# A change to a kernel

A Trainium2 kernel in raw Bass. Each change is traced through the code before it is run; then its result is given, and at the end why.

## The inputs

From the reference program:

~~~python
D_MODEL = 2048
BATCH = 1
SEQ = 256
DEPTH = 1
GRID_W = 64
CTX_LEN = 256
N_MIXERS = 2
S5_GROUP = 16
S5_GROUPS = D_MODEL // S5_GROUP
S5_STATE = 64
S5_DT_MIN = 0.001
S5_DT_MAX = 0.1
HG_HEADS = 16
HG_DK = D_MODEL // HG_HEADS
HG_DV = D_MODEL // HG_HEADS
HG_CHUNK = 32
MLP_HIDDEN = 4 * D_MODEL
NORM_EPS = 1e-6
DEPTH_2 = 2
CONV_DIM = D_MODEL // 2
CONV_GROUPS = 8
CONV_GROUP_DIM = CONV_DIM // CONV_GROUPS
CONV_WIDTH = 31
CONV_PAD = (CONV_WIDTH - 1) // 2
SGU_DIM = D_MODEL // 2
SGU_HEADS = 8
SGU_HEAD_DIM = SGU_DIM // SGU_HEADS
CHUNK = 128
IN_DIM = 2 * CONV_DIM + 2 * SGU_DIM
MIX_DIM = CONV_DIM + SGU_DIM
FNET_GROUPS = 8
FNET_GROUP_DIM = D_MODEL // FNET_GROUPS
D_FF = ((8 * D_MODEL + 3 * 256 - 1) // (3 * 256)) * 256
N_EVEN = (DEPTH_2 + 1) // 2
N_ODD = DEPTH_2 // 2
RMS_EPS = 1e-6
LN_EPS = 1e-5
_first_inputs = second_inputs
_narrow_inputs = second_inputs
_drawn_inputs = setup_inputs
def setup_inputs(seed=0):
    out = dict(first_inputs(seed))
    for name, value in second_inputs(seed + 1).items():
        if name != "x":
            out[name + "_2"] = value
    return out
def setup_inputs(seed=0):
    import zlib
    import numpy as np
    out = dict(_drawn_inputs(seed))
    spreads = {}
    factors = {}
    for name, (base, spread) in spreads.items():
        noise = np.random.default_rng([zlib.crc32(name.encode()), seed]).standard_normal(out[name].shape)
        drawn = base * np.exp(spread * noise) if base else spread * noise
        out[name] = __import__('jax').numpy.asarray(drawn.astype(out[name].dtype))
    for name, factor in factors.items():
        out[name] = (out[name] * factor).astype(out[name].dtype)
    return out
~~~

## The kernel

This version passes the check below. Parts that the changes do not touch are left out, as marked.

~~~python
from contextlib import ExitStack
import numpy as np
import concourse.bass as bass
from concourse import mybir
F32 = mybir.dt.float32
F32R = mybir.dt.float32r
I32 = mybir.dt.int32
ALU = mybir.AluOpType
ACT = mybir.ActivationFunctionType
AX = mybir.AxisListType
P = 128
D = 2048
KT = D // P
TOK = 256
# ... lines 15 to 21 left out
UK, UN = 4, 512
# ... lines 23 to 28 left out
def dft_tables():
# ... lines 30 to 35 left out
    sign = -np.ones((P, 1))
# ... lines 37 to 65 left out
def two_layer_kernel(nc, a, out):
    ctx = ExitStack()
    with ctx:
# ... lines 69 to 86 left out
        ident, ones = consts[:, 0:P], consts[:, P:2 * P]
# ... lines 88 to 180 left out
        QZ = 8 * KB
# ... lines 182 to 184 left out
        W_CONV, PAD = 31, 15
        CONV_POOL = 2
        pad_w = TOK + 2 * PAD
        conv_in = Region(y_at, y_at + 16 * KB)("conv_in", [P, 8, pad_w])
        conv_sq = Region(y_at, y_at + QZ)("conv_sq", [P, 8, TOK])
# ... lines 190 to 195 left out
        acc = ctx.enter_context(nc.psum_tensor("acc", [P, 8, 512], F32))
        ps = [acc[:, i, :] for i in range(8)]
# ... lines 198 to 236 left out
        prep, dve_step, mod_step, pool_prep, pool_step = (
            sem(n) for n in ("prep", "dve_step", "mod_step", "pool_prep", "pool_step"))
# ... lines 239 to 276 left out
        (hi_ready, lo_ready, pe_unit, x_turned, folded, gate_act, h_ready, hid_hi, hid_ready, y_added, y_zero, x_rows_in,
         x_rows_tr, coef_ready, xin_hi, xin_ready, y_sq, y_sum, y_ms, y_root, y_rs, y_normed, x_new, x_sq, x_sum,
         x_ms, x_root, x_rs, xn_ready, xn_shifted, pad_zero, conv_in_ready, conv_in2_ready, conv_dve,
         conv_pool, conv_mul, conv_mean, conv_centred, conv_sqd, conv_var, conv_ms, conv_root, conv_rs, conv_bc, conv_normed,
         conv_out, v_mean, v_mu, v_centred, v_sqd, v_var, v_ms, v_root, v_rs, v_scaled, v_out, v_tr,
         v_sb, sgu_in, ws_tr, ws_sb, mixed, gated, dft_in, f1_done, f1_sb, f2_done, f_hi, f_lo, f_odd, f_even, final_tr, final_sb,
         x_red, y_red, tail_red, scaled, out_done) = (sem(n) for n in """
            hi_ready lo_ready pe_unit x_turned folded gate_act h_ready hid_hi hid_ready y_added y_zero x_rows_in x_rows_tr
            coef_ready xin_hi xin_ready y_sq y_sum y_ms y_root y_rs y_normed x_new x_sq x_sum x_ms x_root x_rs
            xn_ready xn_shifted pad_zero conv_in_ready conv_in2_ready conv_dve conv_pool conv_mul conv_mean
            conv_centred conv_sqd conv_var conv_ms conv_root conv_rs conv_bc conv_normed conv_out v_mean v_mu
# ... lines 288 to 330 left out
                    block_(32 * q + (4 * i + MLP[0]), w_in, q * (4 * UN) + i * UN)
                with sp.Fori(0, 4) as i:
                    block_(32 * q + (4 * i + (MLP[0] + 16)), w_out, i * UN, q * 4)
            with sp.Fori(0, 2) as i:
                block_(8 * i + AB_IN[0], w_ab_in, i * UN)
                block_(8 * i + (AB_IN[0] + 4), w_ab_in, i * UN + D // 2)
            with sp.Fori(0, 4) as i:
                block_(4 * i + (AB_IN[0] + 16), w_ab_in, i * UN + D)
            sp.wait_ge(conv_in_ready, 1)
            sp.wait_ge(conv_in2_ready, 1)
            sp.dma_start(sgub[:, :], a["sgu_b_2"][0]).then_inc(sgu_in, 16)
            sp.dma_start(wsr[:, :, :], a["sgu_w_2"][0].rearrange("h p q -> p h q")).then_inc(sgu_in, 16)
            for i in range(4):
                for k in range(4):
                    unit(AB_OUT[0] + 4 * i + k, k, w_ab_out, MIX_ORDER[k], i * UN)
            def ffn(l, base):
                with sp.Fori(0, FULL) as q:
                    with sp.Fori(0, 4) as i:
                        block_(48 * q + (8 * i + base), w_gate[l], q * (4 * UN) + i * UN)
                        block_(48 * q + (8 * i + (base + 4)), w_up[l], q * (4 * UN) + i * UN)
                    with sp.Fori(0, 4) as i:
                        block_(48 * q + (4 * i + (base + 32)), w_down[l], i * UN, q * 4)
                b2 = base + 48 * FULL
                with sp.Fori(0, REST) as i:
                    block_(8 * i + b2, w_gate[l], i * UN + FULL * 4 * UN)
                    block_(8 * i + (b2 + 4), w_up[l], i * UN + FULL * 4 * UN)
                b3 = b2 + 8 * REST
                for v in range(4 * REST):
                    unit(b3 + v, v % SLOTS, w_down[l], 4 * FULL + v % REST, v // REST * UN)
            ffn(0, FFN0[0])
            block_(FNET[0], w_fnet, 0)
            sp.wait_ge(x_rs, 3)
            sp.dma_start(dft[:, :], a["c_dft"]).then_inc(dft_in, 16)
            with sp.Fori(1, 4) as i:
                block_(4 * i + FNET[0], w_fnet, i * UN)
            ffn(1, FFN1[0])
            for t in range(4):
                dh, th = divmod(t, 2)
                sp.wait_ge(final_sb, t + 1)
                sp.dma_start(out[0, th * P:(th + 1) * P, dh * (D // 2):(dh + 1) * (D // 2)],
                             out_rows[:, t, :]).then_inc(out_done, 16)
            sp.wait_ge(out_done, 64)
        def GEMM_PE(pe):
            def block_(u, blk, half, operand, ready=None, units=4, slot0=0, between=None, after=1, order=None, narrow=False):
                if not isinstance(blk, int):
                    pe.wait_ge(folded, blk + (-1))
                elif blk > 1:
                    pe.wait_ge(folded, blk - 1)
                for k in range(units):
                    slot = (slot0 + k) % SLOTS
                    if ready is not None:
                        ready(k)
                    pe.wait_ge(lo_ready, u + (k + 1))
                    for q in range(UK):
                        for n in range(NT):
                            w = slice(q * UN + n * P, q * UN + (n + 1) * P)
                            bank, kt = ps[4 * half + n], UK * (order[k] if order else k) + q
                            first, last = k + q == 0, k == units - 1 and q == UK - 1
                            if narrow:
                                pe.matmul(bank[:, 0:TOK], w_hi[:, slot, w], operand[:, kt, 0:TOK], start=first, stop=False)
                                pe.matmul(bank[:, 0:TOK], w_hi[:, slot, w], operand[:, kt, TOK:2 * TOK], start=False, stop=False)
                            else:
                                pe.matmul(bank, w_hi[:, slot, w], operand[:, kt, :], start=first, stop=False)
                            ins = pe.matmul(bank[:, 0:TOK], w_lo[:, slot, w], operand[:, kt, 0:TOK], start=False, stop=last)
                    ins.then_inc(pe_unit, 1)
                    if between is not None and k == after:
                        between()
            def xin_from(base):
# ... lines 399 to 409 stand in the diff
                    ins.then_inc(y_sum, 1)
                if not s.to_xin:
                    pe.wait_ge(tail_red, s.n // 2)
                    pe.matmul(ps[1][:, 0:TOK], ones, conv_tmp[:, 0, :], start=True, stop=False)
                for c in range(0 if s.to_xin else NCK - 1, NCK):
                    pe.wait_ge(x_sq, NCK * s.n + c + 1)
# ... lines 416 to 421 stand in the diff
                for h in range(8):
                    ins = pe.transpose(ps[5 + h // 4][:, h % 4 * P:(h % 4 + 1) * P], wsr[:, h, :], ident)
                ins.then_inc(ws_tr, 1)
# ... lines 425 to 430 stand in the diff
                ins.then_inc(v_var, 1)
                def mixed_to(h, n):
                    return ps[4 + h // 2][:, h % 2 * TOK + n * P:h % 2 * TOK + (n + 1) * P]
                pe.wait_ge(ws_sb, 1)
                pe.wait_ge(v_ms, 1)
                for h in range(8):
# ... lines 437 to 458 stand in the diff
                    ins = pe.matmul(ps[7][0:8, 0:TOK], one_column[k], conv_sq[:, k, :], start=(k == 0), stop=(k == 7))
                ins.then_inc(conv_var, 1)
            def spread_conv_rstd():
                pe.wait_ge(conv_rs, 1)
                for k in range(8):
                    ins = pe.matmul(ps[4 + k // 2][:, k % 2 * TOK:(k % 2 + 1) * TOK], ident[0:8, k:k + 1].broadcast_to([8, P]),
                                    rs[0:8, 1, :], start=True, stop=True)
                    if k % 4 == 3:
                        ins.then_inc(conv_bc, 1)
            def fourier():
                pe.wait_ge(folded, FNET[1])
                pe.wait_ge(dft_in, 16)
                def channels(g):
                    pe.wait_ge(f_even, g // 2 + 1)
                    if g >= 2:
                        pe.wait_ge(f1_sb, g - 1)
                    o = ps[2 * (g % 2)]
                    for dt in range(2):
                        pe.matmul(o[:, 0:HALF], hf[:, 2 * g + dt, 0:P], dft_c[:, dt, :], start=(dt == 0), stop=(dt == 1))
                    for dt in range(2):
                        pe.matmul(o[:, TOK:TOK + HALF], odd[:, 2 * g + dt, :], dft_c[:, 2 + dt, :],
                                  start=(dt == 0), stop=False, skip_group_check=True)
                    for dt in range(2):
                        ins = pe.matmul(o[0:1, TOK:TOK + HALF], hf[:, 2 * g + dt, P:P + 1], dft_c[:, dt, :],
                                        start=False, stop=(dt == 1), skip_group_check=True)
                    ins.then_inc(f1_done, 1)
                def tokens(g):
                    pe.wait_ge(f1_sb, g + 1)
                    if g >= 2:
                        pe.wait_ge(f_lo, g - 1)
                    for k in range(2):
                        o = ps[4 + g % 2][:, k * TOK:(k + 1) * TOK]
                        for t in range(2):
                            ins = pe.matmul(o, tmp[:, g % 2, t, k * P:(k + 1) * P], dft_t[:, t, :], start=(t == 0), stop=(t == 1))
                    ins.then_inc(f2_done, 1)
                channels(0)
                for g in range(1, 8):
                    channels(g)
                    tokens(g - 1)
                tokens(7)
            def ffn(base, n, hid0):
                u0, b0 = base
                def sum_of_squares():
                    pe.wait_ge(x_red, n)
                    for part in range(2):
                        ins = pe.matmul(ps[4][:, 0:TOK], ones, conv_tmp[:, part, :], start=(part == 0), stop=(part == 1))
                    ins.then_inc(x_sum, 1)
                def gate_up(u, blk):
                    block_(u, blk, 0, hid)
                    block_(u + 4, blk + 1, 1, hid)
                def down(q):
                    with pe.Fori(0, 2) as i:
                        for j in range(2):
                            block_(48 * q + (8 * i + (u0 + 32 + 4 * j)), 12 * q + (2 * i + (b0 + 8 + j)), j, xin,
                                   hid_from(4 * q + hid0))
                block_(u0, b0, 0, hid, xin_from(X_SEAM[n]), between=sum_of_squares)
                pe.wait_ge(x_ms, n + 1)
                block_(u0 + 4, b0 + 1, 1, hid)
                with pe.Fori(1, 4) as i:
                    gate_up(8 * i + u0, 2 * i + b0)
                down(0)
                with pe.Fori(1, FULL) as q:
                    with pe.Fori(0, 4) as i:
                        gate_up(48 * q + (8 * i + u0), 12 * q + (2 * i + b0))
                    down(q)
                u1, b1 = u0 + 48 * FULL, b0 + 12 * FULL
                with pe.Fori(0, REST) as i:
                    gate_up(8 * i + u1, 2 * i + b1)
# ... lines 527 to 529 left out
            def transpose_x_rows(b):
# ... lines 531 to 533 left out
                for k in range(8):
                    for t in range(2):
                        o = ps[4 * (1 - b) + k // 2]
                        ins = pe.transpose(o[:, k % 2 * TOK + t * P:k % 2 * TOK + (t + 1) * P],
                                           x_rows[:, t, (8 * b + k) * P:(8 * b + k + 1) * P], ident)
# ... lines 539 to 574 left out
            for t in range(4):
                dh, th = divmod(t, 2)
                for k in range(8):
                    pe.wait_ge(xn_ready, SEAMS[5].xn + 2 * dh + k // 4 + 1)
                    ins = pe.transpose(ps[2 * t + k // 4][:, k % 4 * P:(k % 4 + 1) * P], hf[:, 8 * dh + k, th * P:(th + 1) * P], ident)
# ... lines 580 to 589 left out
        def GEMM_ACT(act):
# ... lines 591 to 599 left out
            def square_y(n, c):
                act.wait_ge(y_added, (Y_MLP, Y_FFN0)[n] - NCK + c + 1)
                act.activation(y_sqs[n][:, CH * c:CH * (c + 1), :], y[:, CH * c:CH * (c + 1), :], ACT.Square).then_inc(y_sq, 1)
# ... lines 603 to 620 left out
            def join_raw(n, grp, blk):
                gain, k0 = RAW_GAIN[n], X_SEAM[n]
                for c in range(NCK):
# ... lines 624 to 628 left out
                    act.activation(y[:, CH * c:CH * (c + 1), :], xr[:, CH * c:CH * (c + 1), :], ACT.Square).then_inc(x_sq, 1)
# ... lines 630 to 635 left out
            def square_x(s, c):
                act.wait_ge(*((x_new, NCK * s.n + c + 1) if s.post else (folded, s.block - NCK + c + 1)))
                act.activation(s.sq[:, CH * c:CH * (c + 1), :], xr[:, CH * c:CH * (c + 1), :], ACT.Square).then_inc(x_sq, 1)
# ... lines 639 to 655 left out
                for c in range(REST - 1):
                    split(g2 + 1 + c)
                    square_x(s, c)
                if s.n != 5:
                    split(g2 + REST, slots=(0,))
                square_x(s, REST - 1)
                if s.n != 5:
                    split(g2 + REST, slots=(1, 2, 3))
            def copy_x(b):
                act.wait_ge(x_rows_tr, b + 1)
                act.activation(xr[:, 8 * b:8 * b + 8, :].rearrange("p k t -> p (k t)"),
                               acc[:, 4 * (1 - b):4 * (1 - b) + 4, :].rearrange("p b n -> p (b n)"), ACT.Copy).then_inc(x_turned, 1)
            act.wait_ge(z_lo, KT)
            act.wait_ge(ada_done, 1)
            for i in range(4):
                for g in (2 * i + 1, 2 * i + 2):
                    split(g, slots=(0, 1) if g < 8 else (0,))
                    if g in (3, 4):
                        copy_x(g - 3)
                    if g < 8:
                        split(g, slots=(2, 3))
                if i < 3:
                    act.wait_ge(folded, 2 * i + 2)
                    act.activation(tmp[:, 1], tmp[:, 1], ACT.Sigmoid).then_inc(gate_act, 1)
            for c in range(NCK - 1):
                square_y(0, c)
            split(8, slots=(1, 2))
            act.wait_ge(pe_unit, 32)
            act.wait_ge(folded, 7)
            act.wait_ge(y_added, 4)
            act.activation(tmp[:, 1], sums[1], ACT.Sigmoid).then_inc(folded, 1)
            split(8, slots=(3,))
            seam(SEAMS[0])
            G = MLP[0] // 4
            def up(q):
                with act.Fori(0, 2) as i:
                    for j in range(2):
                        split(8 * q + (2 * i + (G + 1 + j)))
                        hidden(4 * q + (2 * i + j), 2 * i + j, j, hid)
            with act.Fori(0, MLP_PARTS - 1) as q:
                up(q)
                with act.Fori(0, 4) as i:
                    split(8 * q + (i + (G + 5)))
            up(MLP_PARTS - 1)
            G += 8 * (MLP_PARTS - 1)
            split(G + 5)
            split(G + 6)
            square_y(1, 0)
            split(G + 7)
            square_y(1, 1)
            split(G + 8, slots=(0,))
            square_y(1, 2)
            split(G + 8, slots=(1, 2, 3))
            seam(SEAMS[1])
            G = AB_IN[0] // 4
            for j in range(8):
                split(G + 1 + j)
                if j in (0, 2):
                    continue
                place, func = {1: (8, ACT.Sigmoid), 3: (12, ACT.Sigmoid)}.get(j, (4 * j, ACT.Gelu))
                act.wait_ge(pe_unit, AB_IN[0] + 4 * j + 4)
                act.wait_ge(folded, AB_IN[1] + j)
                act.activation(z[:, place:place + 4, :], sums[j % 2], func).then_inc(folded, 1)
            act.wait_ge(ws_tr, 1)
            act.activation(wst[:, :, :], acc[:, 5:7, :].rearrange("p b (h q) -> p (b h) q", q=P), ACT.Copy).then_inc(ws_sb, 1)
            act.wait_ge(v_centred, 1)
            act.activation(tmp[:, :, :, :].rearrange("p a b t -> p (a b) t"), z[:, 24:32, :], ACT.Square).then_inc(v_sqd, 1)
            act.wait_ge(v_ms, 1)
# ... lines 724 to 734 stand in the diff
                act.wait_ge(conv_normed, c + 1)
                for k in range(CH * c, CH * (c + 1)):
                    ins = act.activation(z[:, k, :], z[:, k, :], ACT.Silu, bias=par[:, cols["cln_b"] + k:cols["cln_b"] + k + 1],
                                         scale=par[:, cols["cln_g"] + k:cols["cln_g"] + k + 1])
                ins.then_inc(conv_out, 1)
                act.wait_ge(conv_out, c + 1)
                act.activation(xin[:, CH * c:CH * (c + 1), 0:TOK], z[:, CH * c:CH * (c + 1), :], ACT.Copy).then_inc(xin_hi, 1)
            join_raw(2, AB_OUT[0] // 4, AB_OUT[1])
            ffn(FFN0, SEAMS[3], HID0)
            seam(SEAMS[3])
            for g in range(9):
                if g < 8:
                    act.wait_ge(f1_done, g + 1)
                    if g >= 2:
                        act.wait_ge(f2_done, g - 1)
                    src, dst = ps[2 * (g % 2)], tmp[:, g % 2, 0:2, :]
                    act.activation(dst[:, :, 0:HALF], src.rearrange("p (a t) -> p a t", a=2)[:, :, 0:HALF], ACT.Copy)
                    act.activation(dst[:, 0, HALF:TOK], src[:, P - 1:0:-1], ACT.Copy)
                    act.activation(dst[:, 1, HALF:TOK], src[:, TOK + P - 1:TOK:-1], ACT.Identity, scale=dft_sign).then_inc(f1_sb, 1)
                if g:
                    act.wait_ge(f2_done, g)
                    act.activation(xin[:, 2 * g - 2:2 * g, 0:TOK], ps[4 + (g - 1) % 2].rearrange("p (k t) -> p k t", k=2), ACT.Copy).then_inc(f_hi, 1)
            join_raw(4, FNET[0] // 4, FNET[1])
            ffn(FFN1, SEAMS[5], HID1)
            seam(SEAMS[5])
            for t in range(4):
                act.wait_ge(final_tr, t + 1)
                act.activation(out_rows[:, t, :], acc[:, 2 * t:2 * t + 2, :].rearrange("p b n -> p (b n)"), ACT.Copy).then_inc(final_sb, 1)
        def GEMM_DVE(dve):
            MUL, ADD, SUB = ALU.mult, ALU.add, ALU.subtract
            def split(grp, slots=range(SLOTS)):
                for slot in slots:
                    dve.wait_ge(hi_ready, 4 * grp + (slot + 1))
                    dve.tensor_tensor(w_lo[:, slot, :], raw[:, slot, :, :].rearrange("p k n -> p (k n)"),
                                      w_hi[:, slot, :].bitcast(F32), SUB).then_inc(lo_ready, 1)
            def fold(units_done, half, dst, done=None):
                dve.wait_ge(pe_unit, units_done)
                dve.tensor_reduce(dst, acc[:, 4 * half:4 * half + 4, :].rearrange("p a (t b) -> p a b t", t=2),
                                  AX.X, ADD).then_inc(folded, 1)
            def copy_sums(units_done, half, dst):
                dve.wait_ge(pe_unit, units_done)
                dve.tensor_copy(dst, sums[half]).then_inc(folded, 1)
            def add_sums(units_done, blk, half, dst):
                dve.wait_ge(pe_unit, units_done)
                dve.wait_ge(folded, blk)
                dve.tensor_tensor(dst, dst, sums[half], ADD).then_inc(folded, 1)
            def chunk(c):
                return slice(CH * c, CH * (c + 1)) if isinstance(c, int) else ds(CH * c, CH)
            def rest(dst, src, k, done):
                return dve.tensor_tensor(dst[:, k, TOK:2 * TOK], src, dst[:, k, 0:TOK].bitcast(F32), SUB).then_inc(done, 1)
            def rsqrt(n, src, part, ms, root, done, width, eps):
                dve.tensor_scalar(rs[:, part, :], src, 1.0 / width, eps, MUL, ADD).then_inc(ms, 1)
                dve.wait_ge(root, n)
                dve.reciprocal(rs[:, part, :], rs[:, part, :]).then_inc(done, 1)
                dve.wait_ge(done, n)
            def reduce_y(n):
                dve.wait_ge(y_sq, NCK * n + NCK - 1)
                dve.tensor_reduce(conv_tmp[:, 0, :], y_sqs[n][:, 0:CH * (NCK - 1), :].rearrange("p k t -> p t k"), AX.X, ADD).then_inc(y_red, 1)
            def seam(s):
                n = s.n
                if s.post:
                    dve.wait_ge(y_sum, n + 1)
                    rsqrt(n + 1, ps[0][:, 0:TOK], 0, y_ms, y_root, y_rs, D, EPS)
                    for c in range(NCK):
                        for k in range(CH * c, CH * (c + 1)):
                            ins = dve.scalar_tensor_tensor(y[:, k, :], y[:, k, :], s.post(k), rs[:, 0, :], MUL, MUL)
                        ins.then_inc(y_normed, 1)
                        dve.wait_ge(y_normed, NCK * n + c + 1)
# ... lines 803 to 955 left out
                add_block(y, 32 * q + (8 * i + (MLP[0] + 20 + 4 * j)), 8 * q + (2 * i + (MLP[1] + 4 + j)), j, 2 * i + j,
                          4 * q + (2 * i + (Y_MLP + j)), 4 * q + 5)
            with dve.Fori(0, MLP_PARTS - 1) as q:
                up(q)
                dve.wait_ge(y_zero, 1)
                with dve.Fori(0, 2) as i:
                    for j in range(2):
                        down(q, i, j)
            up(MLP_PARTS - 1)
            for c in range(NCK - 1):
                down(MLP_PARTS - 1, c // 2, c % 2)
            split(8 * MLP_PARTS + G, (0,))
            reduce_y(1)
            split(8 * MLP_PARTS + G, (1, 2))
            down(MLP_PARTS - 1, 1, 1, ())
            split(8 * MLP_PARTS + G, (3,))
            seam(SEAMS[1])
            G = AB_IN[0] // 4
            def convolve(tiles, first, last):
                if first == 0:
                    for k in tiles:
                        dve.tensor_scalar(z[:, k, :], conv_in[:, k, 0:TOK], par[:, cols["dw_w"] + k:cols["dw_w"] + k + 1],
                                          par[:, cols["dw_b"] + k:cols["dw_b"] + k + 1], MUL, ADD).then_inc(conv_dve, 1)
                    first = 1
                before = (4 - CONV_POOL) * W_CONV if tiles[0] > CONV_POOL else 0
                with dve.Fori(first, last) as w:
                    for n, k in enumerate(tiles):
                        x, c = conv_in[:, k, ds(w, TOK)], par[:, ds(8 * w + (cols["dw_w"] + k), 1)]
                        dve.wait_ge(conv_dve, len(tiles) * w + (before + n + 1 - len(tiles)))
                        dve.scalar_tensor_tensor(z[:, k, :], x, c, z[:, k, :], MUL, ADD).then_inc(conv_dve, 1)
            first_half, second_half = range(CONV_POOL, 4), range(4, 8)
            for j in range(8):
                split(G + 1 + j)
                if j in (0, 2):
                    dve.wait_ge(folded, AB_IN[1] + j)
                    copy_sums(AB_IN[0] + 4 * j + 4, 0, z[:, 4 * (j // 2):4 * (j // 2) + 4, :])
                if j == 2:
                    dve.wait_ge(conv_in_ready, 1)
                    dve.wait_ge(pad_zero, 1)
                    convolve(first_half, 0, 16)
                if j == 3:
                    convolve(first_half, 16, W_CONV)
                if j == 4:
                    dve.wait_ge(folded, AB_IN[1] + 4)
                    dve.tensor_tensor(conv_in[:, 4:8, PAD:PAD + TOK], z[:, 4:8, :], z[:, 12:16, :], MUL).then_inc(conv_in2_ready, 1)
                    dve.wait_ge(conv_in2_ready, 1)
                if j >= 4:
                    convolve(second_half, 7 * (j - 4), min(7 * (j - 3), 24))
            zc, zu, zv = z[:, 0:8, :], z[:, 16:24, :], z[:, 24:32, :]
            flat = "p k t -> p (k t)"
            lower = acc[:, 0:4, :].rearrange("p b n -> p (b n)")
            def wide(v):
                return v.unsqueeze(1).broadcast_to([P, 8, TOK])
            dve.wait_ge(v_mean, 1)
            dve.tensor_scalar(rs[:, 1, :], ps[4][:, 0:TOK], 1.0 / (8 * P), None, MUL).then_inc(v_mu, 1)
            dve.wait_ge(v_mu, 1)
            dve.tensor_tensor(zv, zv, wide(rs[:, 1, :]), SUB).then_inc(v_centred, 1)
            convolve(second_half, 24, 27)
            dve.wait_ge(v_var, 1)
            dve.tensor_scalar(rs[:, 0, :], ps[7][:, 0:TOK], 1.0 / (8 * P), LN_EPS, MUL, ADD).then_inc(v_ms, 1)
            convolve(second_half, 27, 28)
            dve.wait_ge(v_root, 1)
            dve.reciprocal(rs[:, 0, :], rs[:, 0, :]).then_inc(v_rs, 1)
            dve.wait_ge(v_rs, 1)
            dve.tensor_tensor(zv, zv, wide(rs[:, 0, :]), MUL).then_inc(v_scaled, 1)
            dve.wait_ge(v_scaled, 1)
            for k in range(8):
                ins = dve.tensor_scalar(z[:, 24 + k, :], z[:, 24 + k, :], par[:, cols["sln_g"] + k:cols["sln_g"] + k + 1],
# ... lines 1024 to 1035 stand in the diff
            dve.wait_ge(conv_var, 1)
            dve.tensor_scalar(rs[0:8, 1, :], ps[7][0:8, 0:TOK], 1.0 / P, LN_EPS, MUL, ADD).then_inc(conv_ms, 1)
            dve.wait_ge(conv_root, 1)
            dve.reciprocal(rs[0:8, 1, :], rs[0:8, 1, :]).then_inc(conv_rs, 1)
            for c in range(2):
                dve.wait_ge(conv_bc, c + 1)
                dve.tensor_tensor(z[:, CH * c:CH * (c + 1), :].rearrange(flat), z[:, CH * c:CH * (c + 1), :].rearrange(flat),
                                  acc[:, 4 + 2 * c:6 + 2 * c, :].rearrange("p b n -> p (b n)"), MUL).then_inc(conv_normed, 1)
            for c in range(2):
                dve.wait_ge(xin_hi, X_MIX + c + 3)
                rest(xin, z[:, CH * c:CH * (c + 1), :], chunk(c), xin_ready)
            join_raw(2, AB_OUT[0], AB_OUT[1], None)
            ffn(FFN0, SEAMS[3], HID0, 3, Y_FFN0)
            fourier(SEAMS[3])
            dve.wait_ge(f2_done, 8)
            join_raw(4, FNET[0], FNET[1], pcol("fnet_b"))
            ffn(FFN1, SEAMS[5], HID1, 3 + HID1 - HID0, Y_FFN1)
            seam(SEAMS[5])
        def GEMM_POOL(pool):
            yflat = y[:, :, :].rearrange("p k t -> p (k t)")
            pool.wait_ge(x_new, NCK)
            pool.memset(yflat, 0.0).then_inc(y_zero, 1)
            pool.wait_ge(x_new, 2 * NCK)
            pool.memset(conv_in[:, :, 0:PAD], 0.0)
            pool.memset(conv_in[:, :, PAD + TOK:], 0.0).then_inc(pad_zero, 1)
            pool.wait_ge(folded, AB_IN[1] + 2)
            pool.tensor_tensor(conv_in[:, 0:4, PAD:PAD + TOK], z[:, 0:4, :], z[:, 8:12, :], ALU.mult).then_inc(conv_in_ready, 1)
            pool.wait_ge(pad_zero, 1)
            pool.wait_ge(conv_in_ready, 1)
            step = 0
            for w in range(W_CONV):
                for k in range(CONV_POOL):
                    x, c = conv_in[:, k, w:w + TOK], par[:, cols["dw_w"] + 8 * w + k:cols["dw_w"] + 8 * w + k + 1]
                    if w == 0:
                        pool.tensor_scalar(z[:, k, :], x, c, par[:, cols["dw_b"] + k:cols["dw_b"] + k + 1],
                                           ALU.mult, ALU.add).then_inc(conv_pool, 1)
                    else:
                        pool.wait_ge(conv_pool, step - 1)
                        pool.tensor_scalar(conv_tmp[:, step % 2, :], x, c, None, ALU.mult).then_inc(conv_mul, 1)
                        pool.wait_ge(conv_mul, step + 1 - CONV_POOL)
                        pool.tensor_tensor(z[:, k, :], z[:, k, :], conv_tmp[:, step % 2, :], ALU.add).then_inc(conv_pool, 1)
                    step += 1
        block = ctx.enter_context(nc.Block())
        MOD = [(0, 1), (2, 3), (6, 8), (10, 12)]
        ADA = [4, 5, 7, 9, 11] + list(range(13, 24))
        BLOCK_COL = {MOD[b][v]: (1 - v) * D + b * UN for b in range(4) for v in range(2)}
        BLOCK_COL.update({m: 2 * D + n * UN for n, m in enumerate(ADA)})
        def ada_units(queue, m, units=range(UK)):
            col = BLOCK_COL[m]
            for k in units:
                if m:
                    queue.wait_ge(ada_unit, 4 * m + (k - 3))
                queue.dma_start(raw[:, k, :, :], w_mod[:, k * UK:(k + 1) * UK, col:col + UN]).then_inc(raw_ready[k], 16)
        @block.sync
        def _(sp):
            sp.dma_start(consts[:, :], a["c_main"]).then_inc(const_in, 16)
            for n, v in enumerate([a["s5_a_re"], a["s5_a_im"]]):
                sp.dma_start(arow[:, n, :], v[0].rearrange("d (q s) p -> (d q) (s p)", s=2)).then_inc(lam_in, 16)
            sp.dma_start(ldt[:, :], a["s5_log_dt"][0].rearrange("d (q s) -> (d q) s", s=2)).then_inc(lam_in, 16)
            sp.dma_start(crow[0:KT, :], rows(a["c_ctx"])).then_inc(crow_in, 16)
            sp.dma_start(crow[KT:2 * KT, :], rows(a["c"][0])).then_inc(crow_in, 16)
            sp.dma_start(s5c[:, :], a["c_s5"]).then_inc(s5c_in, 16)
            for ri in range(2):
                sp.dma_start(braw[:, ri, :, :], b_view[ri]).then_inc(b_in, 16)
            def load_xs(half):
                for s in range(2):
                    sp.dma_start(xs[s * NCH:(s + 1) * NCH, :, :], xch[s][:, 4 * half:4 * half + 4, :]).then_inc(xs_in, 16)
            def load_c(n):
# ... lines 1104 to 1146 left out
        def _(pe):
            pe.wait_ge(const_in, 16)
            pe.wait_ge(ldt_wide, 1)
            for n in range(3):
                ins = pe.transpose(ps[2][:, n * P:(n + 1) * P], arow[:, n, :], ident)
            ins.then_inc(a_tr, 1)
            pe.wait_ge(cond_silu, 1)
            pe.transpose(ps[7][:, 0:2 * KT], crow[:, :], ident[0:2 * KT, 0:2 * KT]).then_inc(cond_tr, 1)
            def transpose_parameters():
                pe.wait_ge(par_in, 16 * (len(par_dma) + len(pre_dma)))
                for t in range(4):
                    pe.transpose(ps[1][:, t * P:(t + 1) * P], prows[:, t, :], ident)
                pe.transpose(ps[7][:, 0:3 * KT], prows[0:3 * KT, 4, :], ident[0:3 * KT, 0:3 * KT]).then_inc(par_tr, 1)
            def select_b(n):
                ri, d = n % 2, n // 2
                for h in range(GRP):
                    bank = ps[3 + 2 * (n % 2) + h // 8]
                    for s in range(2):
                        ins = pe.matmul(bank[s * NST:(s + 1) * NST, (h % 8) * 64:(h % 8 + 1) * 64],
# ... lines 1166 to 1189 left out
                ins.then_inc(ada_col, 1)
            def ada_columns():
                pe.wait_ge(ada_sb, 5)
                for r in range(NT):
                    ins = pe.matmul(ps[3][:, KT * r:KT * (r + 1)], adarow[:, r * P:(r + 1) * P], eye_c[:, 0:KT], start=True, stop=True)
                ins.then_inc(ada_col, 1)
            def spread_modulation(n):
                pe.wait_ge(mod_sb, n // 4 + 1)
                pe.matmul(ps[3][:, 288:320], spread, mrhs[:, n, :], start=True, stop=True).then_inc(mod_tr, 1)
            def transpose_x(n):
                pe.wait_ge(xt_scaled, n + 1)
                if n > 1:
                    pe.wait_ge(y_gelu, n - 1)
                for g in range(GT):
                    ins = pe.transpose(ps[6][:, g * 64:(g + 1) * 64], xt[:, g, :, :].rearrange("c j h -> c (j h)"), ident[0:64, 0:64])
                ins.then_inc(u_tr, 1)
            def transpose_e(n, part):
                pe.wait_ge(bpow_done, n + 1)
                for q in (2 * part, 2 * part + 1):
                    if q == 0:
                        pe.wait_ge(mod_t, n + 1)
                        pe.wait_ge(c_sb, min(n + 2, KT))
                    if q >= 2:
                        pe.wait_ge(e_sb, 4 * n + (q - 1))
                    for r in range(4):
                        ri, cb = divmod(4 * q + r, CB)
                        ins = pe.transpose(ps[3 + 2 * (q % 2)][:, r * P:(r + 1) * P], bpow[:, ri, cb, :], ident)
                    ins.then_inc(e_tr, 1)
            def lag_blocks(n, b):
                pe.wait_ge(cpow_done, n + 1)
                pe.wait_ge(bd_sb, n + 1)
                pe.wait_ge(lpp_sb, min(n + 2, KT))
                pe.wait_ge(e_sb, 4 * (n + 1))
                for d in range(2):
                    to = 7 * GRP * (1 - d)
                    for ri in range(2):
                        for kp in range(GT // 2):
                            ins = pe.matmul(ps[5][32 * kp:32 * kp + 32, to:to + P],
                                            bd[:, 4 * d + kp, ri, :, :].rearrange("p s h -> p (s h)"), cpow[b][:, ri, 4 * d + kp, :],
                                            start=(d + ri == 0), stop=(d + ri == 2), skip_group_check=True)
                ins.then_inc(k_done, 1)
            def states(n, b):
                pe.wait_ge(u_sb, n + 1)
                pe.wait_ge(e_sb, 4 * (n + 1))
                if n:
                    pe.wait_ge(s_done, n)
                for ri in range(2):
                    for cb in range(CB):
                        d, kp = divmod(cb, GT // 2)
                        for s in range(2):
                            uv = u[b][:, 2 * kp + s, :].rearrange("p (q c) -> p q c", q=2)
                            ins = pe.matmul(ps[1 + ri][s * NST:(s + 1) * NST, cb * 64:(cb + 1) * 64],
                                            ew[:, ri, cb, s * NST:(s + 1) * NST], uv[:, :, ::-1] if d else uv, start=True, stop=True)
                ins.then_inc(v_done, 1)
            def outputs(k, b, cp):
                pe.wait_ge(s_done, k + 1)
                pe.wait_ge(t_in, 16 * L * (k + 1))
                for half in range(2):
                    for term in range(5):
                        for q in range(4):
                            g = 4 * half + q
                            kp, s = divmod(g, 2)
                            o = ps[6][32 * q:32 * q + NCH, half * P:(half + 1) * P]
                            if term == 0:
                                ins = pe.matmul(o, u[b][:, g, NCH:2 * NCH], tw[:, g, :], start=True, stop=False)
                                continue
                            d, ri = divmod(term - 1, 2)
                            ins = pe.matmul(o, st[s * NST:(s + 1) * NST, ri, 4 * d + kp, :], cpow[cp][s * NST:(s + 1) * NST, ri, 4 * d + kp, :],
# ... lines 1258 to 1263 stand in the diff
                for i in range(L):
                    ins = pe.matmul(ps[7][:, 256 + i * NCH:256 + (i + 1) * NCH], zt[:, i, :], eye_c, start=True, stop=True)
                ins.then_inc(z_tr, 1)
            pe.wait_ge(s5c_in, 16)
            pe.wait_ge(b_in, 32)
            select_b(0)
            select_b(1)
            pe.wait_ge(b_sb, 1)
            select_b(2)
            pe.wait_ge(b_sb, 2)
            select_b(3)
            pe.wait_ge(cond_ready, 1)
            transpose_parameters()
            mod_rows(0, 0)
            mod_rows(0, 1)
            pe.wait_ge(b_sb, 4)
            mod_columns(0)
            select_c(0)
            mod_rows(1, 0)
            pe.wait_ge(c_sb, 1)
            spread_modulation(0)
            select_c(1)
            transpose_x(0)
            transpose_e(0, 0)
            transpose_e(0, 1)
            mod_rows(1, 1)
            for k in range(-1, KT):
                if k + 1 < KT:
                    lag_blocks(k + 1, CPOW_OF[k + 1])
                    states(k + 1, (k + 1) % 2)
                if k >= 0:
                    outputs(k, k % 2, CPOW_OF[k])
                if k + 1 < KT:
                    if k in (-1, 2, 4):
                        pe.wait_ge(ada_sb, {-1: 2, 2: 3, 4: 4}[k])
                    ada_rows(ADA[k + 1], 15 - (k + 1), (0, 1))
                if k in (-1, 2, 4):
                    mod_columns({-1: 1, 2: 2, 4: 3}[k])
                if k + 2 < KT:
                    spread_modulation(k + 2)
                if k + 3 < KT:
                    select_c(k + 3)
                if k + 2 < KT:
                    transpose_x(k + 2)
                if k >= 0:
                    output_transposes(k)
                if k + 2 < KT:
                    transpose_e(k + 2, 0)
                if k + 1 < KT:
                    ada_rows(ADA[k + 1], 15 - (k + 1), (2, 3))
                if k + 2 < KT:
                    transpose_e(k + 2, 1)
                if 0 <= k < 4:
                    mod_rows(2 + k // 2, k % 2)
                if k == KT - 2:
                    ada_columns()
            GEMM_PE(pe)
        @block.scalar
        def _(act):
            for t, r, k, v in par_dma:
                act.dma_start(prows[r:r + k, t, :], v).then_inc(par_in, 16)
            for r, v in pre_dma:
                act.dma_start(prows[r:r + KT, 4, :], v).then_inc(par_in, 16)
            act.wait_ge(crow_in, 32)
            act.activation(crow[:, :], crow[:, :], ACT.Silu).then_inc(cond_silu, 1)
            act.wait_ge(cond_tr, 1)
            act.wait_ge(cond_zero, 1)
            act.activation(cond[:, :, 15], ps[7][:, KT:2 * KT], ACT.Copy)
# ... lines 1332 to 1355 left out
            def square_x(half):
                act.wait_ge(xs_in, 32 * (half + 1))
                for j in range(4):
                    act.activation(xs[:, j, :], xs[:, j, :], ACT.Square, accum_out=rstd_x[:, 4 * half + j:4 * half + j + 1]).then_inc(xs_sq, 1)
# ... lines 1360 to 1487 left out
        def _(dve):
# ... lines 1489 to 1762 left out
        def _(pool):
# ... lines 1764 to 1846 left out
    arrays.update(c_main=main_consts(), c_s5=s5_consts(), c_dft=dft_tables())
# ... lines 1848 to 1854 left out
~~~

## The check

Each version is built for the chip and then run in the instruction-level simulator with its race detector on. The run must end, and the outputs must be finite and agree with the reference within bounds. A version can fail by a data race, a semaphore race, a deadlock, NaN or inf, wrong values, a read of memory that it has not written, or a refusal by the build. The simulator fills memory that was never written with NaN and refuses most reads of bytes that still belong to an earlier tile.

## Change 1, to the kernel above

~~~diff
--- before.py
+++ after.py
@@ -399,11 +399,15 @@
                 return lambda k: pe.wait_ge(xin_ready, base + k + 1)
             def hid_from(part):
                 return lambda k: pe.wait_ge(hid_ready, part + (k + 2))
+            def unread(bank, n):
+                for _ in range(n):
+                    pe.matmul(bank[:, 0:P], ident, ones, start=True, stop=True)
             def seam(s):
                 pe.wait_ge(folded, s.block - 1)
                 if s.post:
                     pe.wait_ge(y_red, s.n + 1)
                     pe.matmul(ps[0][:, 0:TOK], ones, conv_tmp[:, 0, :], start=True, stop=False)
+                    unread(ps[3], {0: 10, 1: 14}[s.n])
                     pe.wait_ge(y_sq, NCK * (s.n + 1))
                     for k in range(KT - CH, KT):
                         ins = pe.matmul(ps[0][:, 0:TOK], ones, y_sqs[s.n][:, k, :], start=False, stop=(k == KT - 1))
@@ -416,6 +420,7 @@
                     for k in range(CH * c, CH * (c + 1)):
                         ins = pe.matmul(ps[1][:, 0:TOK], ones, s.sq[:, k, :], start=(s.to_xin and k == 0), stop=(k == KT - 1))
                 ins.then_inc(x_sum, 1)
+                unread(ps[3], {0: 31, 1: 26, 3: 20, 5: 14}[s.n])
             def mixer():
                 pe.wait_ge(folded, AB_OUT[1])
                 pe.wait_ge(sgu_in, 32)
@@ -425,6 +430,7 @@
                 for k in range(8):
                     ins = pe.matmul(ps[4][:, 0:TOK], ones, z[:, 24 + k, :], start=(k == 0), stop=(k == 7))
                 ins.then_inc(v_mean, 1)
+                unread(ps[3], 33)
                 pe.wait_ge(v_sqd, 1)
                 for k in range(8):
                     ins = pe.matmul(ps[7][:, 0:TOK], ones, tmp[:, k // 4, k % 4, :], start=(k == 0), stop=(k == 7))
@@ -437,22 +443,23 @@
                     for n in range(2):
                         pe.matmul(mixed_to(h, n), ident[0:8, h:h + 1].broadcast_to([8, P]), sgub[:, :],
                                   start=(h % 2 + n == 0), stop=False, skip_group_check=True)
+                unread(ps[3], 14)
                 pe.wait_ge(v_out, 1)
                 for n in range(2):
                     for h in range(8):
                         ins = pe.transpose(ps[2 * n + h // 4][:, h % 4 * P:(h % 4 + 1) * P], z[:, 24 + h, n * P:(n + 1) * P], ident)
                 ins.then_inc(v_tr, 1)
                 pe.wait_ge(v_sb, 1)
+                pe.wait_ge(conv_dve, (8 - CONV_POOL) * W_CONV)
+                pe.wait_ge(conv_pool, CONV_POOL * W_CONV)
+                for k in range(8):
+                    ins = pe.matmul(ps[k // 2][:, k % 2 * TOK:(k % 2 + 1) * TOK], ones, z[:, k, :], start=True, stop=True)
+                ins.then_inc(conv_mean, 1)
                 for h in range(8):
                     for n in range(2):
                         ins = pe.matmul(mixed_to(h, n), vt[:, n, h, :], wst[:, h, :], start=False, stop=True, skip_group_check=True)
                     if h % 4 == 3:
                         ins.then_inc(mixed, 1)
-                pe.wait_ge(conv_dve, (8 - CONV_POOL) * W_CONV)
-                pe.wait_ge(conv_pool, CONV_POOL * W_CONV)
-                for k in range(8):
-                    ins = pe.matmul(ps[k // 2][:, k % 2 * TOK:(k % 2 + 1) * TOK], ones, z[:, k, :], start=True, stop=True)
-                ins.then_inc(conv_mean, 1)
                 pe.wait_ge(conv_sqd, 1)
                 pe.wait_ge(gated, 2)
                 for k in range(8):
@@ -724,11 +731,11 @@
             act.activation(rs[:, 0, :], rs[:, 0, :], ACT.Sqrt).then_inc(v_root, 1)
             act.wait_ge(v_tr, 1)
             act.activation(vt[:, :, :, :].rearrange("p n h c -> p (n h c)"), acc[:, 0:4, :].rearrange("p b n -> p (b n)"), ACT.Copy).then_inc(v_sb, 1)
+            act.wait_ge(conv_centred, 1)
+            act.activation(conv_sq[:, :, :], z[:, 0:8, :], ACT.Square).then_inc(conv_sqd, 1)
             for c in range(2):
                 act.wait_ge(gated, c + 1)
                 act.activation(xin[:, CH * (c + 2):CH * (c + 3), 0:TOK], z[:, 16 + CH * c:16 + CH * (c + 1), :], ACT.Copy).then_inc(xin_hi, 1)
-            act.wait_ge(conv_centred, 1)
-            act.activation(conv_sq[:, :, :], z[:, 0:8, :], ACT.Square).then_inc(conv_sqd, 1)
             act.wait_ge(conv_ms, 1)
             act.activation(rs[0:8, 1, :], rs[0:8, 1, :], ACT.Sqrt).then_inc(conv_root, 1)
             for c in range(2):
@@ -1024,12 +1031,12 @@
                                         par[:, cols["sln_b"] + k:cols["sln_b"] + k + 1], MUL, ADD)
             ins.then_inc(v_out, 1)
             convolve(second_half, 28, W_CONV)
+            dve.wait_ge(conv_mean, 1)
+            dve.scalar_tensor_tensor(zc.rearrange(flat), lower, -1.0 / P, zc.rearrange(flat), MUL, ADD).then_inc(conv_centred, 1)
             for c in range(2):
                 dve.wait_ge(mixed, c + 1)
                 dve.tensor_tensor(z[:, 16 + CH * c:16 + CH * (c + 1), :].rearrange(flat), z[:, 16 + CH * c:16 + CH * (c + 1), :].rearrange(flat),
                                   acc[:, 4 + 2 * c:6 + 2 * c, :].rearrange("p b n -> p (b n)"), MUL).then_inc(gated, 1)
-            dve.wait_ge(conv_mean, 1)
-            dve.scalar_tensor_tensor(zc.rearrange(flat), lower, -1.0 / P, zc.rearrange(flat), MUL, ADD).then_inc(conv_centred, 1)
             for c in range(2):
                 dve.wait_ge(xin_hi, X_MIX + c + 1)
                 rest(xin, z[:, 16 + CH * c:16 + CH * (c + 1), :], chunk(2 + c), xin_ready)
@@ -1258,6 +1265,9 @@
                                             start=False, stop=(term == 4))
                 ins.then_inc(y_done, 1)
             def output_transposes(n):
+                if n == 7:
+                    for _ in range(17):
+                        pe.matmul(ps[1][:, 0:P], ident, ones, start=True, stop=True)
                 pe.wait_ge(y_gelu, n + 1)
                 if n:
                     pe.wait_ge(z_lo, n)
~~~

### Trace

1. Hunks in diff order:
   - `unread` adds filler matmuls. The seam calls it on `ps[3]` before the `y_sq` wait and after `x_sum`.
   - The mixer gets 33 fillers in `ps[3]` after `v_mean` and 14 more before `v_out`.
   - The mixer's `conv_mean` matmuls (banks 0-3) move ahead of the mixed matmuls (banks 4-7).
   - ACT moves the `conv_sq` Square ahead of the `gated` copies.
   - DVE moves the centring of `zc` ahead of the gating.
   - `output_transposes(7)` gains 17 matmuls into `ps[1][:, 0:P]`.

2. Operands. `ident` and `ones` are SBUF slices of 128 columns, and `const_in` is waited on at the start. Each output is 128 fp32 columns, 512 bytes of one bank. Transposes and sums already use both names, so the fillers are legal matmuls.

3. Seam fillers: can a fold still be reading bank 3? `pe.wait_ge(folded, s.block - 1)` stands first, the same condition under which a half-0 block reuses banks 0-3. The open sum is in bank 0 and later ones are in bank 1. The Trainium skill's PSUM page limits a `first_mm` clear to the bank written, so bank 3 disturbs neither sum. The keys 0, 1, 3, 5 match the seams called on ACT, and `y_sqs[n]` is used for 0 and 1. The next users of bank 3 are PE writes, which land in issue order.

4. Mixer fillers: `pe.wait_ge(folded, AB_OUT[1])` precedes them. Readers then use banks 5-6 (`wst` copy), 4 (`v_mu`) and 7 (`v_ms`). The opened groups lie in 4-7. Bank 3 gets its first useful data from the later transposes, also on PE. No reader meets the fillers.

5. Moved `conv_mean`: do its writes overwrite transposes not yet copied? `pe.wait_ge(v_sb, 1)` comes first, after ACT's copy of banks 0-3. The conv waits are 6*31 = 186 and 2*31 = 62. DVE runs `convolve(second_half, 28, W_CONV)` before its `conv_mean` wait, so 186 is reachable; Pool needs nothing from the mixer. PE then issues the mixed matmuls, ACT waits for `conv_centred`, and DVE reaches `mixed` after centring. No cycle.

6. Does the earlier Square write bytes that the mixed matmuls still read? `conv_sq` is 8192 bytes from `y_at`, inside `conv_in`, which is 8*286*4 = 9152 bytes from the same base. The addresses of `vt` and `wst` are left out. However, ACT writes both while the last `convolve` may still read `conv_in`, so the passing code could not have placed them there. `conv_in` itself is finished through the 186 and 62 waits, `conv_mean` and `conv_centred`. Later, `gated` 2 protects bank 7, and `conv_sqd` implies that banks 0-3 have been read by the centring.

7. S5 filler, loop at k = 7, with KT = 2048/128 = 16. `states(8, 0)` runs right after `lag_blocks` and writes `ps[1 + ri][..., cb * 64:(cb + 1) * 64]`: ri = 0 puts live results in bank 1, cb = 0 and 1 in columns 0-127. It then increments `v_done`. `outputs(7)` waits `s_done` 8, the scan of the earlier state 7.

8. What comes before `output_transposes(7)`? `ada_rows`, `spread_modulation(9)`, `select_c(10)` and `transpose_x(9)`. The last waits `xt_scaled` 10 and `y_gelu` 8, the latter belonging to output 7. The wait that names consumption of state 8 is `s_done` 9: `states(9)` has it (`pe.wait_ge(s_done, n)`) and `outputs(8)` too, both in the next trip. The fillers precede even the function's own `y_gelu` and `z_lo` waits.

9. So 17 matmuls write bank 1, columns 0-127, with no printed wait on the reader of state 8. Could PE order help? It orders the fillers after the state matmuls only, and so ensures that live columns are overwritten if the reader is late. The other engines' S5 loops are left out; no printed line shows `y_gelu` 8 or `xt_scaled` 10 implying that read. At n = 15 no next state would exist, but the test is `n == 7`.

10. Ranking. The mixer reorder and the bank 3 fillers close. What remains is the bank 1 filler, unordered with the read of state 8's results. The detector should report that PSUM access before any output comparison can show overwritten states. Forecast: a data race.

Verdict before the run: it fails with a data race (chance of passing: 30 in 100).

### Result

The version failed with a data race.

~~~text
PsumBankConflict: PSUM bank conflict (core 0): DVE READ(acc) and the earlier PE WRITE(acc) both use PSUM bank 1, partitions 0-31, and nothing orders them: the earlier instruction is PE instruction #1559 and engine DVE is only synchronized with PE instructions through #1482.
Prior Instruction I-3211 :  PE Matmult out=[dt.float32@acc_set+512:[[4096, 128], [1, 128]]] in=[dt.float32@consts_51_set+128:[[272, 128], [1, 128]], dt.float32@consts_51_set:[[272, 128], [1, 128]]] start_tensor_calc=True stop_tensor_calc=True tile_size=(128, 128) tile_position=(0, 0) 
Current Instruction I-16580 : DVE TensorTensor out=[dt.float32@mz_76_set:[[1024, 128], [1, 512]]] in=[dt.float32@acc_set+512:[[4096, 128], [1, 512]], dt.float32@pt0_74_set:[[1024, 128], [1, 512]]] op=AluOpType.mult  update:S[dve_step]++1
~~~

## Trying a fix

Steps 7 to 9 found this fault: PE instruction #1559 is a filler of `output_transposes(7)`, DVE instruction I-16580 the multiply that reads bank 1, and DVE is synchronized only through #1482. A repair can write a bank whose readers are already awaited; `transpose_x(9)`, just before, offers bank 6.

~~~diff
--- before.py
+++ after.py
@@ -1208,4 +1208,7 @@
                 if n > 1:
                     pe.wait_ge(y_gelu, n - 1)
+                if n == 9:
+                    for _ in range(17):
+                        pe.matmul(ps[6][:, 0:P], ident, ones, start=True, stop=True)
                 for g in range(GT):
                     ins = pe.transpose(ps[6][:, g * 64:(g + 1) * 64], xt[:, g, :, :].rearrange("c j h -> c (j h)"), ident[0:64, 0:64])
@@ -1266,7 +1269,4 @@
                 ins.then_inc(y_done, 1)
             def output_transposes(n):
-                if n == 7:
-                    for _ in range(17):
-                        pe.matmul(ps[1][:, 0:P], ident, ones, start=True, stop=True)
                 pe.wait_ge(y_gelu, n + 1)
                 if n:
~~~

The 17 fillers now follow the waits under which the transposes of `transpose_x(9)` already overwrite bank 6, and those transposes replace columns 0-127 before `u_tr` rises. No wait is added, so no new cycle can form, and the results of state 8 in bank 1 stay untouched. The remaining risk is a later fault in the seams or the mixer that this one hid, above all in the left-out placement of `vt` and `wst`; it looks small. Chance of passing: 86 in 100.

The patched version passed the check.

The run confirms that the fillers under the waits of `transpose_x(9)` cause no reported conflict; the patched version was not run on a chip. The patch cures the fault: state 8's bank is no longer written early, and no wait is added. All 17 fillers stay, but they now stand ahead of the transposes that raise `u_tr`. Which engine reads bank 6 rests on left-out lines. The other hunks were tested only together.

## Why change 1 failed

The rule comes from the PSUM page of the Trainium skill: a PE write and a DVE read of one bank and quadrant need an order, whichever columns they touch. Before the change `pe.wait_ge(s_done, n)` in `states(n)` stood between one state's reader and the next state's writes to banks 1 and 2.

The fault is real on a chip too: overlap raises `PSUM_COLLISION`, and fillers that land before the read replace state values in columns 0-127.

The trace in hindsight. The forecast was right. Steps 7 to 9 decided it. Step 9 left open whether `y_gelu` 8 or `xt_scaled` 10 might imply the read; that rested on the left-out S5 loops of the other engines, and the result settles it, since DVE's read and the filler are unordered. Step 6 settled the addresses of `vt` and `wst` by leaning on the passing kernel rather than on printed lines. The patched version keeps the mixer reorder and the bank 3 fillers, which supports steps 3 to 6 in the simulator.

To carry over. When filler matmuls are put into a software-pipelined loop, find which later iteration's results already sit in the chosen PSUM bank, and require a wait, direct or implied, that orders the filler after their reader; a wait that implies only the current iteration's reader is not enough.
